# A change to a kernel

A Trainium2 kernel in raw Bass. Each change is traced through the code before it is run; then its result is given, and at the end why.

## The inputs

From the reference program:

~~~python
D_MODEL = 1024
BATCH = 1
SEQ = 2048
DEPTH = 1
DEC_BATCH = 8
DEC_SEQ = 4
PAST_LEN = 16384
PAGE_SIZE = 128
ML_HEADS = 4
ML_DK = D_MODEL // 8
ML_DV = D_MODEL // 8
ML_WIDTH = ML_HEADS * ML_DV
ML_CHUNK = 64
GATE_SOFTCAP = 15.0
SWA_HEADS = 8
SWA_KV_HEADS = 2
SWA_HD = D_MODEL // 16
SWA_GROUP = SWA_HEADS // SWA_KV_HEADS
SWA_WIDTH = SWA_HEADS * SWA_HD
WINDOW = 128
REL_BUCKETS = 32
REL_MAX_DIST = 128
MIX_WIDTH = ML_WIDTH + SWA_WIDTH
D_FF = -(-8 * D_MODEL // (3 * 256)) * 256
ALPHA = (2.0 * DEPTH) ** 0.25
BETA = (8.0 * DEPTH) ** -0.25
LN_EPS = 1e-5
NORM_EPS = 1e-6
NEG_INF = -1e30
IN_SIZES = (ML_HEADS * ML_DK, ML_HEADS * ML_DK, ML_WIDTH, ML_WIDTH, ML_HEADS, ML_HEADS,
            SWA_WIDTH, SWA_KV_HEADS * SWA_HD, SWA_KV_HEADS * SWA_HD)
VALUE_COL_GROUPS = (2, 8)
IN_COLS = sum(IN_SIZES)
kernel_name = "hymba_mlstm_swa_sink_step"
_drawn_inputs = setup_inputs
def setup_inputs(seed: int = 0) -> dict:
    key = jax.random.key(seed)
    ks = jax.random.split(key, 20)
    f32 = jnp.float32
    def nrm(k, shape, s):
        return jax.random.normal(k, shape, f32) * s
    wb = min(WINDOW, PAST_LEN)
    col_scale = jnp.concatenate([jnp.full((n,), BETA if i in VALUE_COL_GROUPS else 1.0, f32)
                                 for i, n in enumerate(IN_SIZES)])
    return {
        "x_prompt": nrm(ks[0], (BATCH, SEQ, D_MODEL), 1.0),
        "x_sample": nrm(ks[1], (DEC_BATCH, DEC_SEQ, D_MODEL), 1.0),
        "state_mlstm_C": nrm(ks[2], (DEPTH, DEC_BATCH, ML_HEADS, ML_DK, ML_DV), 0.05),
        "state_mlstm_n": nrm(ks[3], (DEPTH, DEC_BATCH, ML_HEADS, ML_DK), 0.1),
        "state_mlstm_m": nrm(ks[4], (DEPTH, DEC_BATCH, ML_HEADS), 1.0),
        "cache_swa_k": nrm(ks[5], (DEPTH, DEC_BATCH, wb, SWA_KV_HEADS, SWA_HD), 1.0),
        "cache_swa_v": nrm(ks[6], (DEPTH, DEC_BATCH, wb, SWA_KV_HEADS, SWA_HD), BETA),
        "w_in": nrm(ks[7], (DEPTH, D_MODEL, IN_COLS), D_MODEL ** -0.5) * col_scale,
        "b_igate": nrm(ks[8], (DEPTH, ML_HEADS), 0.1),
        "b_fgate": jnp.linspace(3.0, 6.0, ML_HEADS, dtype=f32)[None] + nrm(ks[9], (DEPTH, ML_HEADS), 0.1),
        "ml_norm_g": 1.0 + nrm(ks[10], (DEPTH, ML_WIDTH), 0.02),
        "swa_sinks": nrm(ks[11], (DEPTH, SWA_HEADS), 0.5),
        "rel_bias": nrm(ks[12], (REL_BUCKETS, SWA_HEADS), 0.1),
        "w_out": nrm(ks[13], (DEPTH, MIX_WIDTH, D_MODEL), BETA * MIX_WIDTH ** -0.5),
        "ln1_g": 1.0 + nrm(ks[14], (DEPTH, D_MODEL), 0.02),
        "ln1_b": nrm(ks[15], (DEPTH, D_MODEL), 0.02),
        "w_ffn_in": nrm(ks[16], (DEPTH, D_MODEL, 2 * D_FF), BETA * D_MODEL ** -0.5),
        "w_ffn_out": nrm(ks[17], (DEPTH, D_FF, D_MODEL), BETA * D_FF ** -0.5),
        "ln2_g": 1.0 + nrm(ks[18], (DEPTH, D_MODEL), 0.02),
        "ln2_b": nrm(ks[19], (DEPTH, D_MODEL), 0.02),
    }
def setup_inputs(seed=0):
    import zlib
    import numpy as np
    out = dict(_drawn_inputs(seed))
    spreads = {}
    factors = {'ml_norm_g': 24.666,
     'swa_sinks': 200.0,
     'rel_bias': 110.453,
     'ln1_g': 7.837,
     'ln1_b': 7.769,
     'ln2_g': 24.083,
     'ln2_b': 23.638}
    for name, (base, spread) in spreads.items():
        noise = np.random.default_rng([zlib.crc32(name.encode()), seed]).standard_normal(out[name].shape)
        drawn = base * np.exp(spread * noise) if base else spread * noise
        out[name] = jnp.asarray(drawn.astype(out[name].dtype))
    for name, factor in factors.items():
        out[name] = (out[name] * factor).astype(out[name].dtype)
    return out
~~~

## The kernel

This version passes the check below. Parts that the changes do not touch are left out, as marked.

~~~python
from contextlib import ExitStack
import numpy as np
import concourse.bass as bass
from concourse import mybir
F32 = mybir.dt.float32
F32R = mybir.dt.float32r
ALU = mybir.AluOpType
ACT = mybir.ActivationFunctionType
AX = mybir.AxisListType
P = 128
D = 1024
KD = D // P
SEQ = 2048
DB, DT = 8, 4
NS = DB * DT
NT = SEQ + NS
NG = 5
TG = NT // NG
TOK = 104
NTT = TG // TOK
# ... lines 21 to 51 left out
assert NG * TG == NT and NTT * TOK == TG
# ... lines 53 to 74 left out
def load_gates(sp, io, t):
    def get(dst, src):
        sp.dma_start(dst, src).then_inc(t["loaded"], 16)
    for i, (n, bias) in enumerate((("gi", "b_ig"), ("gf", "b_fg"))):
        get(t[n][:], bass.AP(tensor=io["gateT"].tensor, offset=i * H * NT, ap=[[NT, H], [C, NC], [1, C]]))
        get(t[n + "_s"][:], io["gateT"][i * H:i * H + H, SEQ:NT])
        get(t["small"][:, i:i + 1], bass.AP(tensor=io[bias].tensor, offset=0, ap=[[1, H], [0, NC], [1, 1]]))
        get(t["small_s"][:, i:i + 1], io[bias])
# ... lines 83 to 101 left out
SPAN = 2 * W
# ... lines 103 to 121 left out
class Stream:
    def __init__(self, nc, io, m):
        self.nc, self.io = nc, io
# ... lines 125 to 146 left out
        last = {2: gate_tile(1), 3: gate_tile(2), 4: gate_tile(3)}.get(v)
# ... lines 148 to 175 left out
    def rest(self, pool, n):
        pool.wait_ge(self.hi_done, n + 1)
        self.nc.gpsimd.tensor_tensor(self.wlo[:, n % 4], self.raw[:, n % 4], self.whi[:, n % 3].bitcast(F32),
                                     ALU.subtract).then_inc(self.lo_done, 1)
# ... lines 180 to 193 left out
    def split_x(self, dve, v, q):
        x, ks = VISITS[v][1], slice(q * XQ, q * XQ + XQ)
        dve.wait_ge(self.x_hi, 4 * v + q + 1)
        self.nc.vector.tensor_tensor(self.xl[x][:, ks], self.xraw[x][:, ks], self.xh[x][:, ks].bitcast(F32),
                                     ALU.subtract).then_inc(self.x_split, 1)
# ... lines 199 to 210 left out
        self.S = {n: m.sem("c_" + n) for n in self.NAMES}
# ... lines 212 to 223 left out
def mixers(nc, io, keep, outs, s_inp, stream, chunks, sample, ps):
    cols, sbias, ident = keep["cols"], keep["sbias"], keep["ident"]
# ... lines 226 to 231 left out
    bias = m.sb("bias", [P, 8, SPAN])
# ... lines 233 to 259 left out
    after = t.sb("after", [1, H, NC])
    before = t.sb("before", [1, H, NC])
# ... lines 262 to 287 left out
    root = w.sb("root", [P, H])
# ... lines 289 to 295 left out
    acc, w01, ce, kd, fb = ps
    heads_out = ce[:, :, 0:258].rearrange("p b (h e) -> p b h e", e=P + 1)
    update = [kd[:, h * 129:h * 129 + 129] for h in range(3)] + [fb[:, 0:129]]
# ... lines 299 to 304 left out
    S, wait = chunks.S, chunks.wait
# ... lines 306 to 317 left out
    def sync(sp):
# ... lines 319 to 347 left out
        for dst, src in ((ident[:], io["c_ident"]), (anti[:], io["c_anti"]), (repl[:], io["c_repl"]), (smask[:], io["c_smask"])):
# ... lines 349 to 408 left out
    def gpsimd(pool):
        def exponents(c):
            pool.wait_ge(rows_in, c * 16 + 16)
            wait(pool, "kw_ready", c - 1)
            nc.gpsimd.tensor_tensor(decay[:], xs[:, :, 0], causal[:].unsqueeze(1).broadcast_to([P, H, C]),
# ... lines 414 to 418 left out
        def open_gate(c):
            wait(pool, "tanh_ready", c)
            nc.gpsimd.tensor_tensor(gate[:], gate[:], ones[:].unsqueeze(2).broadcast_to([P, H, C]), ALU.add).then_inc(S["gate_sum"], 1)
            wait(pool, "gate_sum", c)
            nc.gpsimd.tensor_tensor(gate[:], gate[:], gml[:].unsqueeze(2).broadcast_to([P, H, C]),
# ... lines 424 to 428 left out
        nc.gpsimd.tensor_tensor(glo[:, :, 0:8], graw[:], ghi[:, :, 0:8].bitcast(F32), ALU.subtract).then_inc(g_split, 1)
# ... lines 430 to 438 left out
        for n in range(CUT):
            x.rest(pool, n + 3)
            if n == 6:
                pool.wait_ge(table_in, 16 * 4)
                pool.wait_ge(ga, SROWS)
                nc.gpsimd.tensor_copy(sbias[:, :, 0:P], srow_all[:, 0:P].unsqueeze(1).broadcast_to([P, 2, P])).then_inc(gq, 1)
                for half in range(2):
                    nc.gpsimd.tensor_tensor(sbias[:, half, P:].rearrange("p (b t) -> p b t", t=DT),
                                            smask[:, half].rearrange("p (b t) -> p b t", t=DT),
                                            srow_all[:, P:132].unsqueeze(1).broadcast_to([P, DB, DT]), ALU.add).then_inc(gq, 1)
# ... lines 449 to 460 left out
    def tensor(pe):
# ... lines 462 to 474 left out
        def turn_window(c, r):
            wait(pe, "nmx_ready", c, r // 2 * 2 + 2)
            wait(pe, "p_normed", c, r + 1)
            for gr in range(2):
                for half in range(2):
                    last = pe.transpose(w01[:, r % 2, (2 * gr + half) * W:(2 * gr + half + 1) * W],
                                        pw[:, r % 2, gr, half * W:half * W + W], ident[:])
# ... lines 482 to 490 left out
        def turn(c):
# ... lines 492 to 498 left out
            for h in range(H):
                last = pe.transpose(ce[:, 0, h * C:h * C + C], ring[:, MV + h, place(c)], ident[:])
# ... lines 501 to 505 left out
            for h in range(H):
                last = pe.transpose(kd[:, h * C:h * C + C], ring[:, MK + h, place(c)], ident[:])
            last.then_inc(S["k_turned"], 1)
            wait(pe, "swa_mixed", c - 1)
            pe.transpose(fb[:, 0:P], ring[:, SV, place(c)], ident[:]).then_inc(S["sv_turned"], 1)
# ... lines 511 to 531 left out
        def values(c):
            window_values(c, 1).then_inc(S["swa_out"], 1)
            wait(pe, "hn_ready", c)
            for h in range(H):
                last = pe.transpose(kd[:, h * C:h * C + C], hn[:, h], ident[:])
# ... lines 537 to 540 left out
        for n in range(CUT):
# ... lines 542 to 552 left out
            if n == GATES_AT + 3:
                pe.wait_ge(gd, OWN)
                for i, a in enumerate((b, own)):
                    last = pe.transpose(fb[0:1, i * R:i * R + R], a[:, C - 1:C], ident[0:R, 0:R])
                last.then_inc(gp, 1)
            if n == GATES_AT + 4:
                pe.wait_ge(gd, BEFORE)
                pe.transpose(fb[0:R, 256:257], before[:].rearrange("a h c -> a (h c)"), ident[0:1, 0:1]).then_inc(gp, 1)
            if n == GATES_AT + 6:
                pe.wait_ge(ga, SCALES)
                pe.wait_ge(gd, SAMPLE_X)
                for i, (a, a_s) in enumerate(((u, us), (em, ems))):
                    pe.transpose(kd[:, i * R:i * R + R], a[:], ident[0:R, 0:R])
                    last = pe.transpose(kd[0:NS, 2 * R + i * H:2 * R + i * H + H], a_s[:], ident[0:H, 0:H])
# ... lines 567 to 582 left out
    def scalar(act):
        def window_exp(c, r):
# ... lines 585 to 587 left out
            for gr in range(2):
                a = 2 * r + gr
                last = nc.scalar.activation(pw[:, r % 2, gr, keys], pw[:, r % 2, gr, keys], ACT.Exp, bias=nmx[:, a:a + 1],
# ... lines 591 to 608 left out
        def turned(c):
# ... lines 610 to 616 left out
            for h in range(H):
                last = nc.scalar.activation(decay[:, h], decay[:, h], ACT.Exp, bias=ucol[:, s, 0, h:h + 1])
# ... lines 619 to 623 left out
        def mixed(c):
# ... lines 625 to 628 left out
            for h in range(H):
                last = nc.scalar.activation(hn[:, h], heads_out[:, h // 2, h % 2, 0:P], ACT.Square,
                                            accum_out=ssq[:, h:h + 1])
            last.then_inc(S["ssq_ready"], 1)
        def windows(c):
# ... lines 634 to 637 left out
            nc.scalar.activation(root[:], root[:], ACT.Sqrt).then_inc(S["root_ready"], 1)
# ... lines 639 to 655 left out
        for n in range(CUT):
# ... lines 657 to 661 left out
            if n == 5:
# ... lines 663 to 665 left out
                for i in range(4):
                    act.wait_ge(gp, HANK + i)
                    src = (w01, ce)[i // 2][:, i % 2, :].rearrange("p (h k) -> p h k", k=2 * W)
                    a(nc.scalar.activation(bias[:, 2 * i:2 * i + 2], src, ACT.Copy))
                assert a.k == BIASES
            if n == GATES_AT:
                act.wait_ge(gd, CAPPED_BIAS)
                for pre, small_x, i in ((gi, small, 2), (gf, small, 3), (gis, small_s, 2), (gfs, small_s, 3)):
                    a(nc.scalar.activation(pre[:], pre[:], ACT.Tanh, scale=1 / CAP, bias=small_x[:, i:i + 1]))
# ... lines 675 to 709 left out
    def vector(dve):
# ... lines 711 to 735 left out
        def window_max(v, c, r):
# ... lines 737 to 742 left out
            for gr in range(2):
                a, hd = 2 * r + gr, gr * J + r
                last = nc.vector.tensor_tensor_reduce(
                    pw[:, r % 2, gr, keys], w01[:, gr, (r % 2) * SPAN + keys.start:(r % 2) * SPAN + SPAN], bias[:, hd, keys], 1.0,
# ... lines 747 to 754 left out
        def normalise(v, c, pair):
# ... lines 756 to 759 left out
            v(nc.vector.reciprocal(snk[:, a], snk[:, a]))
            for r in (2 * pair, 2 * pair + 1):
                nc.vector.tensor_tensor(pw[:, r % 2], pw[:, r % 2], snk[:, 2 * r:2 * r + 2].unsqueeze(2).broadcast_to([P, 2, SPAN]),
                                        ALU.mult).then_inc(S["p_normed"], 1)
        def turned(v, c):
# ... lines 765 to 780 left out
            nc.vector.scalar_tensor_tensor(kw[:], kd[:].rearrange("p (h e) -> p h e", e=P), ML_SCALE,
                                           decay[:, :, C - 1:C].broadcast_to([P, H, P]), ALU.mult, ALU.mult).then_inc(S["kw_ready"], 1)
            normalise(v, c, 0)
        def mixed(v, c):
            s = c % 2
            wait(dve, "out_ml", c)
            nc.vector.tensor_copy(den[:].rearrange("p (b h) -> p b h", h=2).unsqueeze(3),
# ... lines 788 to 797 left out
            v(nc.vector.reciprocal(rec[:], rec[:]))
        def windows(v, c):
# ... lines 800 to 803 left out
            v(nc.vector.tensor_tensor(root[:], ssq[:], rec[:], ALU.mult))
            v(nc.vector.tensor_tensor(root[:], root[:], rec[:], ALU.mult))
            nc.vector.tensor_scalar(root[:], root[:], 1.0 / P, NORM_EPS, ALU.mult, ALU.add).then_inc(S["msq_ready"], 1)
            normalise(v, c, 1)
        def normed(v, c):
            wait(dve, "root_ready", c)
            v(nc.vector.reciprocal(root[:], root[:]))
            v(nc.vector.tensor_tensor(rec[:], rec[:], root[:], ALU.mult))
            nc.vector.tensor_tensor(hn[:].rearrange("p (b h) e -> p b h e", h=2), heads_out[:, :, :, 0:P],
                                    rec[:].rearrange("p (b h) -> p b h", h=2).unsqueeze(3).broadcast_to([P, 2, 2, P]),
# ... lines 814 to 832 left out
        for n in range(CUT):
# ... lines 834 to 872 left out
            if n == GATES_AT + 4:
# ... lines 874 to 877 left out
                d(nc.vector.tensor_tensor(gx[:, 0], b[:], run[:], ALU.subtract))
                d(nc.vector.tensor_scalar(gx[:, 1], gx[:, 0], inherited[:, 0:1], None, ALU.add))
                assert d.k == EXPONENTS
                d(nc.vector.tensor_tensor(u[:], gi[:], b[:], ALU.subtract))
                assert d.k == U
                d(nc.vector.tensor_copy(m_end[:], after[:, :, NC - 1]))
            if n == GATES_AT + 5:
# ... lines 885 to 891 left out
                d(nc.vector.tensor_tensor(gxs[:, 0], b_s[:], runs[:], ALU.subtract))
                d(nc.vector.tensor_copy(m_last[:], at_step(runs, DT - 1)))
                d(nc.vector.tensor_tensor(gxs[:, 1].rearrange("h (c t) -> h c t", t=DT),
                                          gxs[:, 0].rearrange("h (c t) -> h c t", t=DT),
                                          m0[:].unsqueeze(2).broadcast_to([H, DB, DT]), ALU.add))
                d(nc.vector.tensor_tensor(us[:], gis[:], b_s[:], ALU.subtract))
# ... lines 898 to 919 left out
        nc.vector.tensor_copy(nlast[:].unsqueeze(2), state[:, :, P:P + 1]).then_inc(dve_s, 1)
# ... lines 921 to 949 left out
class Norm:
    SIGNALS = "summed mean_full centred squared sq_summed var_full root_done rstd_done scaled ready".split()
    def __init__(self, nc, m, keep, mean, var):
        self.nc, self.keep, self.mean, self.var = nc, keep, mean[:, 0:TG], var[:, 0:TG]
        self.total, self.root = m.sb("total", [P, TG]), m.sb("root", [P, TG])
        (self.summed, self.mean_full, self.centred, self.squared, self.sq_summed, self.var_full, self.root_done, self.rstd_done,
# ... lines 956 to 958 left out
    def every_tile(self, a, k=KD):
        return a.unsqueeze(1).broadcast_to([P, k, TG])
    def reduce(self, x, part, of, signal):
        ts = slice(TG // of * part, TG // of * (part + 1))
        ins = self.nc.vector.tensor_reduce(self.total[:, ts], self.over_tiles(x[:, :, ts]), AX.X, ALU.add)
        if part == of - 1:
            ins.then_inc(signal, 1)
    def sum(self, x, part=0, of=1):
        self.reduce(x, part, of, self.summed)
    def sum_squares(self, dve, n, sq, part=0, of=1):
        dve.wait_ge(self.squared, n + 1)
        self.reduce(sq, part, of, self.sq_summed)
    def with_all(self, x, stat, op, part, of, signal):
        ks = slice(KD // of * part, KD // of * (part + 1))
        ins = self.nc.vector.tensor_tensor(x[:, ks], x[:, ks], self.every_tile(stat, KD // of), op)
        if part == of - 1:
            ins.then_inc(signal, 1)
    def centre(self, dve, n, x, part=0, of=1):
        dve.wait_ge(self.mean_full, n + 1)
        self.with_all(x, self.mean, ALU.subtract, part, of, self.centred)
    def invert(self, dve, n, part=0, of=1):
        ts = slice(TG // of * part, TG // of * (part + 1))
        dve.wait_ge(self.root_done, n + 1)
        ins = self.nc.vector.reciprocal(self.var[:, ts], self.root[:, ts])
        if part == of - 1:
            ins.then_inc(self.rstd_done, 1)
    def scale(self, dve, n, x, part=0, of=1):
        dve.wait_ge(self.rstd_done, n + 1)
        self.with_all(x, self.var, ALU.mult, part, of, self.scaled)
    def take_mean(self, pe, n):
        pe.wait_ge(self.summed, n + 1)
        pe.matmul(self.mean, self.keep["mean_of"][:], self.total[:], start=True, stop=True).then_inc(self.mean_full, 1)
    def take_variance(self, pe, n):
        pe.wait_ge(self.sq_summed, n + 1)
        pe.matmul(self.var, self.keep["mean_of"][:], self.total[:], start=True, stop=True).then_inc(self.var_full, 1)
    def square(self, act, n, sq, x, part=0, of=1):
        act.wait_ge(self.centred, n + 1)
        ks = slice(KD // of * part, KD // of * (part + 1))
        ins = self.nc.scalar.activation(sq[:, ks], x[:, ks], ACT.Square)
        if part == of - 1:
            ins.then_inc(self.squared, 1)
    def take_root(self, act, n):
        act.wait_ge(self.var_full, n + 1)
        self.nc.scalar.activation(self.root[:], self.var, ACT.Sqrt, bias=self.keep["eps"][:, 0:1]).then_inc(self.root_done, 1)
    def gain(self, act, n, x, which, lo, hi):
        act.wait_ge(self.scaled, n + 1)
        gb = self.keep["gb"]
        for k in range(lo, hi):
            last = self.nc.scalar.activation(x[:, k], x[:, k], ACT.Identity, scale=gb[:, 2 * which, k:k + 1], bias=gb[:, 2 * which + 1, k:k + 1])
        if hi == KD:
            last.then_inc(self.ready, 1)
def layer_inputs(nc, stream):
    slab = lambda name, at, dt: Store(nc, AHEAD_AT + at).sb(name, [P, KD, P], dt)
    m = Store(nc, HIGH_AT)
    return {
# ... lines 1014 to 1020 left out
        "S": {n: m.sem("l_" + n) for n in
              "consts x_in hi_done lo_done slab_done evac x1_hi x1_split silu_done h_hi h_split".split()},
    }
def tail(nc, io, keep, s_inp, outs, stream, chunks, taken, ahead, norm, ps):
    cols, ident, sbias = keep["cols"], keep["ident"], keep["sbias"]
    x, L = stream, ahead["S"]
    nxt, ah, al = ahead["nxt"], ahead["ah"], ahead["al"]
    LAST = PROJ + 4 * KD - 1
# ... lines 1029 to 1046 left out
    den, rec, ssq, root = (m.sb(n, [NS, H]) for n in ("s_den", "s_rec", "s_ssq", "s_root"))
# ... lines 1048 to 1051 left out
    acc, kv, ho, sc, wi = ps
    norm_at = {"sum": CUT + 1, "mean": CUT + 2, "centre": CUT + 3, "square": CUT + 4, "sum_sq": CUT + 5, "variance": CUT + 7, "scale": CUT + 8, "gain": CUT + 9}
# ... lines 1054 to 1058 left out
    S = {n: m.sem("s_" + n) for n in names}
    sig = {n: m.sem("s_v_" + n) for n in ("expo", "prob", "kw", "nmx", "snk", "wprob", "pt", "den", "msq", "hn", "state", "mixed", "tok", "qb", "qs")}
    def sync(sp):
# ... lines 1062 to 1065 left out
        for n in range(CUT, SLABS):
# ... lines 1067 to 1071 left out
            if n == CUT:
                chunks.done(sp)
                sp.dma_start(nxt[:], io["pre"][0]).then_inc(L["x_in"], 16)
                for i, a in enumerate(("g1", "b1", "g2", "b2")):
                    sp.dma_start(keep["gb"][:, i], io[a]).then_inc(L["consts"], 16)
# ... lines 1077 to 1093 left out
    def gpsimd(pool):
# ... lines 1095 to 1098 left out
        nc.gpsimd.memset(keep["mean_of"][:], 1.0 / D).then_inc(S["zeroed"], 1)
        nc.gpsimd.memset(keep["eps"][:], LN_EPS).then_inc(S["zeroed"], 1)
        for n in range(CUT, SLABS):
            if n + 3 < SLABS:
                x.rest(pool, n + 3)
            for b in range(DB):
                if UPDATES - 2 + b // 2 == n:
# ... lines 1106 to 1110 left out
                    nc.gpsimd.tensor_tensor(kw[:, b % 2], ktok[:], decay[:, :, e:e + 1].broadcast_to([NS, H, P]), ALU.mult).then_inc(sig["kw"], 1)
            for i in range(3):
                if n == FFN_AT + (2, 3, 5)[i]:
                    pool.wait_ge(L["hi_done"], i + 1)
                    nc.gpsimd.tensor_tensor(ahead["wlo"][i][:], ahead["raw"][i][:], ahead["whi"][i][:].bitcast(F32), ALU.subtract).then_inc(L["lo_done"], 1)
    def tensor(pe):
# ... lines 1117 to 1124 left out
        for n in range(CUT, SLABS):
            x.slab(pe, acc, n)
            if n == FIRST:
                chunks.wait(pe, "pt_copied", NC - 1, 4)
                chunks.done(pe)
                for i, a in enumerate((SK, SV)):
                    last = pe.transpose(sc[0:NS, P + i * P:2 * P + i * P], inp[:, a], ident[:])
                for h in range(H):
                    pe.transpose(kv[0:NS, 0, h * P:h * P + P], inp[:, MK + h], ident[:])
                    last = pe.transpose(kv[0:NS, 1, h * P:h * P + P], inp[:, MV + h], ident[:])
# ... lines 1135 to 1158 left out
            if n == TURNED:
                pe.wait_ge(sig["wprob"], 1)
                for half in range(2):
                    pe.transpose(wi[:, half * P:half * P + P], swin[:, half, 0:W], ident[:])
                    last = pe.transpose(wi[0:NS, 256 + half * P:256 + half * P + P], swin[:, half, W:W + NS], ident[:])
                last.then_inc(S["p_turned"], 1)
            if n == OUT:
# ... lines 1166 to 1172 left out
                for h in range(H):
                    last = pe.transpose(wi[:, h * NS:h * NS + NS], hn[:, h], ident[0:NS, 0:NS])
                last.then_inc(S["h_turned"], 1)
            if n == norm_at["mean"]:
# ... lines 1177 to 1187 left out
    def scalar(act):
        a = Steps(act, S["a_done"])
        for n in range(CUT, SLABS):
# ... lines 1191 to 1196 left out
            if n == SCORES:
                act.wait_ge(sig["nmx"], 1)
                for half in range(2):
                    a(nc.scalar.activation(swin[:, half], swin[:, half], ACT.Exp, bias=nmx[:, half:half + 1],
# ... lines 1201 to 1203 left out
            if n == HEADS:
                act.wait_ge(sig["den"], 1)
                for h in range(H):
                    a(nc.scalar.activation(hn[:, h], heads_out[:, h // 2, h % 2, 0:P], ACT.Square, accum_out=ssq[:, h:h + 1]))
            if n == TURNED:
                act.wait_ge(sig["msq"], 1)
                a(nc.scalar.activation(root[:], root[:], ACT.Sqrt))
# ... lines 1211 to 1215 left out
            if n == norm_at["gain"]:
                act.wait_ge(L["consts"], 64)
# ... lines 1218 to 1231 left out
    def vector(dve):
        v = Steps(dve, S["v_done"])
        for n in range(CUT, SLABS):
# ... lines 1235 to 1267 left out
            if n == SCORES:
                dve.wait_ge(taken["state_in"], 16 * STATE_LOADS)
                nc.vector.tensor_copy(state[:, :, P:P + 1], n0[:].unsqueeze(2)).then_inc(sig["state"], 1)
            if n == HEADS:
                dve.wait_ge(S["a_done"], 5)
                v(nc.vector.tensor_tensor(snk[:], snk[:], psums[:], ALU.add))
                v(nc.vector.reciprocal(snk[:], snk[:]))
# ... lines 1275 to 1278 left out
                nc.vector.tensor_copy(den[:].rearrange("p (b h) -> p b h", h=2).unsqueeze(3), heads_out[:, :, :, P:P + 1]).then_inc(sig["den"], 1)
# ... lines 1280 to 1282 left out
                v(nc.vector.reciprocal(rec[:], rec[:]))
                dve.wait_ge(S["a_done"], 9)
                v(nc.vector.tensor_tensor(root[:], ssq[:], rec[:], ALU.mult))
                v(nc.vector.tensor_tensor(root[:], root[:], rec[:], ALU.mult))
                nc.vector.tensor_scalar(root[:], root[:], 1.0 / P, NORM_EPS, ALU.mult, ALU.add).then_inc(sig["msq"], 1)
                v(nc.vector.tensor_scalar(gate[:], gate[:], 1.0, 0.5, ALU.add, ALU.mult))
                v(nc.vector.tensor_tensor(gate[:], gate[:], gml[:].unsqueeze(2).broadcast_to([P, H, NS]), ALU.mult))
            if n == TURNED:
# ... lines 1291 to 1294 left out
                v(nc.vector.reciprocal(root[:], root[:]))
                v(nc.vector.tensor_tensor(rec[:], rec[:], root[:], ALU.mult))
                nc.vector.tensor_tensor(hn[:].rearrange("p (b h) e -> p b h e", h=2), heads_out[:, :, :, 0:P],
                                        rec[:].rearrange("p (b h) -> p b h", h=2).unsqueeze(3).broadcast_to([NS, 2, 2, P]),
# ... lines 1299 to 1320 left out
            if n == HIGH_AT + 1:
                dve.wait_ge(L["x1_hi"], 1)
                nc.vector.tensor_tensor(al[:], nxt[:], ah[:].bitcast(F32), ALU.subtract).then_inc(L["x1_split"], 1)
            for b in range(DB):
                if UPDATES + b // 2 == n:
# ... lines 1326 to 1332 left out
                    else:
                        v(last)
                        nc.vector.tensor_copy(n0[:].unsqueeze(2), state[:, :, P:P + 1]).then_inc(sig["state"], 1)
# ... lines 1336 to 1358 left out
def layer(nc, io, keep, stream, ahead, norm, chunk_outs, updated, ps):
    SUM, MEAN, CENTRE, SQUARE, SUM_SQ, VARIANCE, ROOT, SCALE, GAIN, STORE = 0, 2, 2, 3, 4, 6, 6, 7, 8, 10
    LAST = NG - 1
    NORMS = 1 + 2 * LAST
    raw4, wlo4, whi3, nxt, raw_in, S = (ahead[n] for n in ("raw", "wlo", "whi", "nxt", "raw_in", "S"))
    def memory(name, at, shape):
        return Store(nc, at).sb(name, shape), Store(nc, at).sb(name + "_r", shape, F32R)
    lows = [(lo, hi, memory(f"low{lo}", LOW_AT + lo * TILE, [P, hi - lo, TG])) for lo, hi in ((0, 44), (44, 64), (64, LOW))]
    def low(a, b, rounded=False):
        lo, _, t = next(x for x in lows if x[0] <= a < x[1])
        return t[rounded][:, a - lo:b - lo]
# ... lines 1370 to 1380 left out
    acc = (ps[3], ps[4], ps[0][0], ps[0][1])
    bank = lambda i: acc[i % 4][:, 0:TG]
    m = Store(nc, 0)
    y_out, parts_done, moved, y_done, corrected, mean_read, centred_rest = (
        m.sem("l_" + n) for n in "y_out parts_done moved y_done corrected mean_read centred_rest".split())
# ... lines 1386 to 1390 left out
    def h_hi(area, a, b):
        return low(a, b, True) if area == "A" else high_r[:, a:b]
    def h_lo(area, a, b, rounded=True):
        if area == "A":
            return low(KF + a, KF + b, rounded)
        return low(44 + a, 44 + b, rounded) if b <= 20 else (high_r if rounded else high)[:, 2 + a:2 + b]
    H_PIECES = ((0, 4), (4, 8), (8, 12), (12, 16), (16, 20), (20, 22))
    BLOCKS = ("B11", "T1", "T2", "B21", "T3", "T4", "B22")
    def block(r, n):
        if n < 3:
            return low(64 + 4 * n, 68 + 4 * n), low(64 + 4 * n, 68 + 4 * n, True)
        n -= 3
        if r == 2:
            return low(4 * n, 4 * n + 4), low(4 * n, 4 * n + 4, True)
        if n < 5:
            return low(44 + 4 * n, 48 + 4 * n), low(44 + 4 * n, 48 + 4 * n, True)
# ... lines 1407 to 1439 left out
    LATE = {17: (7, "sum"), 18: (7, "mean"), 19: (7, "sum_sq"), 20: (7, "variance"), 21: (7, "scale"), 22: (8, "sum"), 23: (8, "mean"),
            24: (8, "sum_sq"), 25: (8, "variance"), 26: (8, "scale")}
    PARTS = [(name, i, of) for name, of in (("sum", 4), ("mean", 1), ("centre", 2), ("square", 2), ("sum_sq", 4), ("variance", 1), ("invert", 2),
                                            ("scale", 4), ("gain", 4), ("store", 1)) for i in range(of)]
    def pair_norm(j, name):
        if name == "P5" and j >= 1:
            return 2 * (j - 1)
        return 2 * (j - 2) + 1 if name == "P1" and j >= 2 else None
    def pair_part(j, name):
        at = pair_norm(j, name)
        return PARTS[at] if at is not None and at < len(PARTS) else (None, None, None)
    NORM = {
        1: (low(44, 52), low(64, 72), 0, 1, 2), 2: (low(52, 60), low(64, 72), 0, 2, 3),
        3: (low(44, 52), low(64, 72), 0, 3, 4), 4: (low(52, 60), low(64, 72), 0, 4, 5),
        5: (low(14, 22), low(34, 42), 1, 0, 10),
        6: (high[:, 14:22], low(56, 64), 1, 1, 15),
        7: (high[:, 0:8], high[:, 8:16], 1, 2, 18), 8: (low(64, 72), low(55, 63), 1, 3, 18),
    }
# ... lines 1458 to 1464 stand in the diff
        eng.wait_ge(chunk_outs["st_out"], 32)
        eng.wait_ge(chunk_outs["kv_out"], 32)
        for i in range(STAGES):
            eng.wait_ge(stream.stage_out[i], len(range(i, NG * KD, STAGES)) * 16)
    def through(eng, step):
        eng.wait_ge(S["slab_done"], step + 1)
    def pair_steps():
        out = [(0, 0, "P1")]
        for j in range(KF):
            out += [(0, j + 1 if name == "P1" else j, name) for name in ORDER if j < KF - 1 or name != "P1"]
        return [(n, j, name) for n, (_, j, name) in enumerate(out)]
    def sync(sp):
        def load_half(r, i):
            place, _ = loaded[r, "half", i]
            t, k = divmod(i, 2)
            sp.dma_start(half[half_place(r, i)[0]][0][:], io["w2"][2 * (t % KD) + k]).then_inc(raw_in[place], 16)
        def load_unit(r, j, k):
            sp.dma_start(raw4[unit(r, j)[k]][:], io["wB"][KD + 2 * j + k]).then_inc(raw_in[unit(r, j)[k]], 16)
# ... lines 1483 to 1509 left out
        def halves(r, n):
            for i in range(n):
# ... lines 1512 to 1521 left out
                    load_unit(r + 1, 1, 1)
                staged_here = not (r == 2 and i >= HALVES)
                if i % 2 and staged_here:
                    store_tile(r, i // 2)
                if i % 2 == 0 and staged_here:
                    if i == 0:
                        if r:
                            store_hidden(r, KF - 1)
                            sp.wait_ge(hb_out, 16 * KF * r)
                    load_residual(r, i // 2)
                if r and i == 0:
                    area = AREAS[r][1]
                    sp.dma_start(h_lo(area, 0, 20, False), io["hb"][:, 0:20]).then_inc(hb_in, 16)
                    sp.dma_start(h_lo(area, 20, 22, False), io["hb"][:, 20:22]).then_inc(hb_in, 16)
                if r < 2 and i == X_AT_HALF[r + 1]:
                    sp.wait_ge(x1_out, 16 * NG)
                    load_pair(r + 1)
                if r == 2 and i == HALVES:
                    sp.wait_ge(stage_out, 16 * staged(2, KD))
# ... lines 1541 to 1546 stand in the diff
        sp.dma_start(io["x1"][0], nxt[:]).then_inc(x1_out, 16)
        for n in range(IN):
            through(sp, n)
            if n + 4 < IN:
                sp.dma_start(raw4[n % 4][:], io["wB"][KD + n + 4]).then_inc(raw_in[n % 4], 16)
            if n == 0:
                memory_free(sp)
                sp.wait_ge(updated, DB + 1)
                load_norm(1)
            if n == 6:
                load_norm(2)
            for k in (3, 4):
                if n == 10 * (k - 1) - 3:
                    sp.wait_ge(x1_out, 16 * (k - 1))
                    load_norm(k)
            if n > 1 and n % 10 == 1:
                store_norm(n // 10)
            if n == IN - 3:
                load_half(0, 0)
# ... lines 1566 to 1593 left out
            halves(r, 2 * HALVES)
        for k in range(KD):
            sp.wait_ge(y_done, k + 1)
            sp.dma_start(io["y"][k, :, LAST * TG:NT], last_x[:, k]).then_inc(y_out, 16)
        sp.wait_ge(y_out, 16 * (LAST + KD))
    def gpsimd(pool):
        def rest(lo, raw, hi, step):
            pool.wait_ge(S["hi_done"], step + 1)
            nc.gpsimd.tensor_tensor(lo, raw, hi.bitcast(F32), ALU.subtract).then_inc(S["lo_done"], 1)
        def halves(r, n):
            for i in range(n):
                a, b = half_place(r, i)
                rest(half[a][1][:], half[a][0][:], half[b][1][:], half_step(r, i))
        for n in range(3, IN):
            rest(wlo4[n % 4][:], raw4[n % 4][:], whi3[n % 3][:], n)
        halves(0, HALVES)
        for r in (1, 2):
            for n, j, name in pair_steps():
                pool.wait_ge(adds, 4 * ((r - 1) * KF + j) + (3 if name == "P1" else 4))
# ... lines 1613 to 1621 stand in the diff
            place, n = loaded[key]
            act.wait_ge(raw_in[place], n)
        def round_half(r, i):
            a, b = half_place(r, i)
            is_loaded((r, "half", i))
            if r == 0 and i < 2:
                act.wait_ge(norm.sq_summed, 5)
            if r and i == 0:
                through(act, product_step(r, KF - 1, "P1"))
            if r and i == 1:
                through(act, product_step(r, KF - 1, "P2"))
            if i == 2:
                through(act, half_step(r, 0) - 1)
            if i == 3:
                if r:
                    act.wait_ge(combines, combined(r, KF - 1, "HB"))
                    act.wait_ge(hb_out, 16 * KF * r)
                else:
                    act.wait_ge(S["h_split"], KF)
# ... lines 1641 to 1689 left out
        def pair_norms(r, name, part, of):
            k = 4 + r
            x, sq, which, _, _ = NORM[k]
            if name == "square":
                norm.square(act, k, sq, x, part, of)
            if name == "variance":
                norm.take_root(act, k)
            if name == "gain":
                norm.gain(act, k, x, which, part * KD // of, (part + 1) * KD // of)
        def late_norms(i):
# ... lines 1700 to 1703 left out
            if at == "mean":
# ... lines 1705 to 1748 left out
                if name == "P4":
                    round_hidden(r, j)
                if name == "P1":
                    copy_m1(r, j)
                if name == "P3":
                    open_gate(r, j, "GATE_B", u4)
                if n + 4 < PRODUCTS:
                    round_block(r, n + 4)
                pair_norms(r, *pair_part(j, name))
                if (j, name) == (KF - 1, "P2"):
                    round_half(r, 0)
                if (j, name) == (KF - 1, "P7"):
                    round_half(r, 1)
                if (j, name) == (KF - 1, "P3"):
                    round_half(r, 2)
            halves(r, 2 * HALVES)
        x = last_x
        for a, (lo, hi) in enumerate(((0, 4), (4, 7), (7, 8))):
# ... lines 1767 to 1776 stand in the diff
    def tensor(pe):
        def products(to, step, hi, lo, xs, first, last):
            pe.wait_ge(S["hi_done"], step + 1)
            for c, (xh, xl) in enumerate(xs):
                pe.matmul(to, hi[:, c], xh, start=(first and c == 0), stop=False)
                pe.matmul(to, hi[:, c], xl, start=False, stop=False)
            pe.wait_ge(S["lo_done"], step + 1)
            for c, (xh, xl) in enumerate(xs):
                ins = pe.matmul(to, lo[:, c], xh, start=False, stop=(last and c == len(xs) - 1))
            ins.then_inc(S["slab_done"], 1)
        def norms(n):
            k, at = norm_step(n)
            if k is None:
                return
            if at == MEAN:
                norm.take_mean(pe, k)
            if at == VARIANCE:
                norm.take_variance(pe, k)
        def pair_norms(r, name, part, of):
            if name == "mean":
# ... lines 1797 to 1799 left out
        def late_norms(i):
            k, at = LATE.get(i, (None, None))
            if at == "mean":
# ... lines 1803 to 1805 left out
        def halves(r, n):
            for i in range(n):
# ... lines 1808 to 1828 left out
                if r == 2 and i == n - 2:
                    norm.take_mean(pe, NORMS)
# ... lines 1831 to 1840 left out
            norms(n)
        halves(0, HALVES)
        for r in (1, 2):
            steps = list(pair_steps())
            for n, j, name in steps:
                if n == 0:
                    pe.wait_ge(S["x1_split"], 1 + 7 * r)
                if n < 4:
                    pe.wait_ge(S["evac"], evacuated(r - 1, 4 + n if r == 1 else 12 + (n + 2) % 4))
                else:
                    _, i, was = steps[n - 4]
                    if was == "P1":
                        pe.wait_ge(copies, copied(r, i, "M1"))
                    else:
                        pe.wait_ge(combines, combined(r, i, {"P5": "U4", "P6": "U2", "P2": "GATE_A", "P7": "U3", "P4": "UP_A", "P3": "GATE_B"}[was]))
                x = operand[name]
                xh, xl = block(r, HI_AT[x])[1], block(r, LO_AT[x])[1]
                products(bank(n), base(r) + n, blocks_hi[:, n % 4], weights(r, j, name, True), [(xh[:, k], xl[:, k]) for k in range(KD // 2)],
                         True, True)
# ... lines 1860 to 1872 stand in the diff
            through(dve, 2 * j + 1)
            if j:
                dve.wait_ge(S["h_split"], j)
            nc.vector.tensor_tensor(hbuf, silu[j % 2], bank(2 * j + 1), ALU.mult).then_inc(S["evac"], 2)
            dve.wait_ge(S["evac"], 2 * j + 2)
            hh = h_hi("A", j, j + 1)[:, 0]
            nc.vector.tensor_copy(hh, hbuf).then_inc(S["h_hi"], 1)
            dve.wait_ge(S["h_hi"], j + 1)
            nc.vector.tensor_tensor(h_lo("A", j, j + 1)[:, 0], hbuf, hh.bitcast(F32), ALU.subtract).then_inc(S["h_split"], 1)
        def sum_blocks(r, j):
            gate, up = (raw4[i] for i in unit(r, j))
            a11, a21, a22 = gate[:, 0:4], up[:, 0:4], up[:, 4:8]
            s1, s2 = sums[:, 0], sums[:, 1]
            done = 4 * ((r - 1) * KF + j)
            for k in range(2):
                place, n = loaded[r, "unit", j, k]
                dve.wait_ge(raw_in[place], n)
            if j:
# ... lines 1891 to 1895 left out
            nc.vector.tensor_tensor(s2, s1, a11, ALU.subtract).then_inc(adds, 1)
            nc.vector.tensor_tensor(a21, a11, a21, ALU.subtract).then_inc(adds, 1)
        def last_sum(r, j):
# ... lines 1899 to 1902 left out
            nc.vector.tensor_tensor(s4, a12, s2, ALU.subtract).then_inc(adds, 1)
        def hidden(r, j, name):
# ... lines 1905 to 1922 left out
            if name == "P4":
# ... lines 1924 to 1932 left out
                signal(nc.vector.tensor_tensor(h_lo(area, j, j + 1)[:, 0], u2, hh.bitcast(F32), ALU.subtract))
# ... lines 1934 to 1937 left out
        def add(r, t):
            through(dve, half_step(r, 2 * t + 1))
            if r == 2 and t >= KD:
                x = last_x[:, t - KD]
# ... lines 1942 to 1962 left out
        def pair_norms(r, name, part, of):
            k = 4 + r
            x, sq, which, _, there = NORM[k]
            if name == "sum":
                dve.wait_ge(S["x_in"], 16 * there)
                norm.sum(x, part, of)
            if name == "centre":
                norm.centre(dve, k, x, part, of)
            if name == "sum_sq":
                norm.sum_squares(dve, k, sq, part, of)
            if name == "invert":
                norm.invert(dve, k, part, of)
            if name == "scale":
                norm.scale(dve, k, x, part, of)
        def late_norms(i):
# ... lines 1978 to 1984 left out
            if at == "mean":
# ... lines 1986 to 1991 left out
        def tokens(r, i):
            raw = {n: block(r, LO_AT[n])[0] for n in BLOCKS}
            b12, done = block(r, HI_AT["T4"])[0], 4 * (r - 1)
            if i == 1:
                dve.wait_ge(S["x_in"], 16 * X_IN[r])
                nc.vector.tensor_tensor(raw["T1"], b12, raw["B11"], ALU.subtract).then_inc(t_made, 1)
                dve.wait_ge(t_made, done + 1)
                nc.vector.tensor_tensor(raw["T2"], raw["B22"], raw["T1"], ALU.subtract).then_inc(t_made, 1)
            if i == 2:
                nc.vector.tensor_tensor(raw["T3"], raw["B22"], b12, ALU.subtract).then_inc(t_made, 1)
                dve.wait_ge(t_made, done + 2)
                nc.vector.tensor_tensor(raw["T4"], raw["B21"], raw["T2"], ALU.subtract).then_inc(t_made, 1)
            if 3 <= i < 10:
                n = BLOCKS[i - 3]
                dve.wait_ge(S["x1_hi"], 1 + 7 * (r - 1) + i - 2)
                nc.vector.tensor_tensor(block(r, LO_AT[n])[1], raw[n], block(r, HI_AT[n])[1].bitcast(F32),
                                        ALU.subtract).then_inc(S["x1_split"], 1)
        def move(lo, hi):
            nc.vector.scalar_tensor_tensor(x[:, lo:hi], norm.every_tile(norm.mean, hi - lo), -KD / (KD - 1), x[:, lo:hi],
                                           ALU.mult, ALU.add).then_inc(moved, 1)
        def add_squares(to, a, b, k):
            nc.vector.tensor_tensor(to, last_squares[:, a], last_squares[:, b], ALU.add).then_inc(parts_done, 1)
            dve.wait_ge(parts_done, k)
        def halves(r, n):
            for i in range(n):
# ... lines 2017 to 2021 left out
                if r and 2 <= i < 2 + len(H_PIECES):
# ... lines 2023 to 2025 left out
                    nc.vector.tensor_tensor(h_lo(area, a, b), h_lo(area, a, b, False), h_hi(area, a, b).bitcast(F32),
                                            ALU.subtract).then_inc(S["h_split"], 1)
                if r < 2:
                    tokens(r + 1, i - X_AT_HALF[r + 1])
# ... lines 2030 to 2036 left out
        halves(0, HALVES)
        for r in (1, 2):
            for n, j, name in pair_steps():
                hidden(r, j, name)
                if name == "P6" and j + 1 < KF:
                    sum_blocks(r, j + 1)
                if name == "P7" and j + 1 < KF:
                    last_sum(r, j + 1)
                pair_norms(r, *pair_part(j, name))
            halves(r, 2 * HALVES)
        x = last_x
        dve.wait_ge(S["evac"], evacuated(2, 2 * KD - 2))
        norm.sum(x[:, 0:KD - 1])
        dve.wait_ge(norm.mean_full, NORMS + 1)
        move(0, 4)
        move(4, 7)
        dve.wait_ge(norm.squared, NORMS + 1)
        add_squares(last_squares[:, 0:2], slice(0, 2), slice(2, 4), 1)
        add_squares(part, 0, 1, 2)
# ... lines 2056 to 2076 stand in the diff
    io["gateT"] = nc.dram_tensor("gateT", [8, NT], F32, kind="Internal").ap()
    io["xsT"] = nc.dram_tensor("xsT", [H, 2, NT], F32, kind="Internal").ap()
    io["ext"] = nc.dram_tensor("ext", [8, HJ], F32, kind="Internal").ap()
    io["mixT"] = nc.dram_tensor("mixT", [8, P, NT], F32, kind="Internal").ap()
    io["pre"] = nc.dram_tensor("pre", [NG, P, KD, TG], F32, kind="Internal").ap()
    io["x1"] = nc.dram_tensor("x1", [NG, P, KD, TG], F32, kind="Internal").ap()
    io["z"] = nc.dram_tensor("z", [NG, P, KD, TG], F32, kind="Internal").ap()
    io["hb"] = nc.dram_tensor("hb", [P, KF, TG], F32, kind="Internal").ap()
    with ExitStack() as ctx:
        psum = lambda name, shape: ctx.enter_context(nc.psum_tensor(name, shape, F32))
        ps = ([psum(f"acc{i}", [P, 512]) for i in range(2)], psum("w01", [P, 2, 512]), psum("ce", [P, 2, 512]), psum("kd", [P, 512]), psum("fb", [P, 512]))
        m = Store(nc, BASE)
        keep = {
            "mean_of": m.sb("mean_of", [P, P]),
            "eps": m.sb("eps", [P, 1]),
            "gb": m.sb("gb", [P, 4, KD]),
            "ident": m.sb("ident", [P, P]),
            "cols": m.sb("cols", [P, NC + 1, 2 * H]),
            "sbias": m.sb("sbias", [P, 2, P + NS]),
# ... lines 2096 to 2102 left out
        norm = Norm(nc, Store(nc, NORM_AT), keep, ps[1][:, 0], ps[1][:, 1])
        first = mixers(nc, io, keep, outs, s_inp, stream, chunks, sample, ps)
        second, updated = tail(nc, io, keep, s_inp, outs, stream, chunks, sample, ahead, norm, ps)
        third = layer(nc, io, keep, stream, ahead, norm, outs, updated, ps)
# ... lines 2107 to 2128 left out
def constants():
# ... lines 2130 to 2141 left out
    return {
        "c_ident": eye, "c_anti": eye[::-1], "c_onehot": onehot,
# ... lines 2144 to 2153 left out
def layout(a):
# ... lines 2155 to 2177 left out
    out.update({
        "sinks": sinks[heads].reshape(1, 8),
        "sink_col": np.broadcast_to(sinks.reshape(1, 2, 1, J), (4, 2, DT, J)).reshape(P, 1),
# ... lines 2181 to 2199 left out
    io = {n: nc.dram_tensor("in_" + n, a.shape, F32, kind="ExternalInput").ap() for n, a in arrays.items()}
# ... lines 2201 to 2213 left out
~~~

## The check

Each version is built for the chip and then run in the instruction-level simulator with its race detector on. The run must end, and the outputs must be finite and agree with the reference within bounds. A version can fail by a data race, a semaphore race, a deadlock, NaN or inf, wrong values, a read of memory that it has not written, or a refusal by the build. The simulator fills memory that was never written with NaN and refuses most reads of bytes that still belong to an earlier tile.

## Change 1, to the kernel above

~~~diff
--- before.py
+++ after.py
@@ -1458,7 +1458,12 @@
     X_IN = {1: 9, 2: 14}
     X_AT_HALF = {1: 2, 2: 16}
     last_x, last_squares = high[:, 16:24], low(44, 52)
-    part, mean_sq, mean_copy = (low(i, i + 1)[:, 0] for i in (52, 53, 54))
+    part, spread, mean_copy = (low(i, i + 1)[:, 0] for i in (52, 53, 54))
+    by_token = lambda i: low(73, 74)[0:TOK, 0, i * NTT:(i + 1) * NTT]
+    mean_sq, corrected_var, inverse = (by_token(i) for i in range(3))
+    every = low(73, 74)[0:TOK, 0, 16:16 + P]
+    ident = low(72, 73)[:, 0, 0:P]
+    mean_by_token, var_by_token = (ps[2][0:TOK, i, 0:NTT] for i in range(2))
     def memory_free(eng):
         eng.wait_ge(ahead["sample_stored"], 4 * 16)
         eng.wait_ge(ahead["state_stored"], 2 * 16)
@@ -1541,6 +1546,8 @@
                     load_norm(7)
                     load_norm(8)
                     sp.dma_start(last_x, io["x1"][LAST]).then_inc(S["x_in"], 16)
+                if r == 2 and i == 5:
+                    sp.dma_start(ident, io["c_ident"]).then_inc(S["consts"], 16)
                 if r == 2 and i in (23, 28):
                     store_norm(7 if i == 23 else 8)
         sp.wait_ge(norm.ready, 1)
@@ -1613,9 +1620,10 @@
                 rest(weights(r, j, name, True), weights(r, j, name, False), blocks_hi[:, n % 4], base(r) + n)
             halves(r, 2 * HALVES)
         x = last_x
+        nc.gpsimd.memset(every, 1.0).then_inc(centred_rest, 1)
         pool.wait_ge(mean_read, 2)
         pool.wait_ge(moved, 3)
-        for k in range(4, KD):
+        for k in range(2, KD):
             nc.gpsimd.tensor_tensor(x[:, k], x[:, k], mean_copy, ALU.subtract).then_inc(centred_rest, 1)
     def scalar(act):
         def is_loaded(key):
@@ -1767,10 +1775,11 @@
             act.wait_ge(moved, a + 1)
             nc.scalar.activation(last_squares[:, lo:hi], x[:, lo:hi], ACT.Square).then_inc(norm.squared, 1)
         act.wait_ge(norm.mean_full, NORMS + 2)
-        nc.scalar.activation(mean_sq, norm.mean, ACT.Square).then_inc(mean_read, 1)
         nc.scalar.activation(mean_copy, norm.mean, ACT.Copy).then_inc(mean_read, 1)
+        act.wait_ge(norm.mean_full, NORMS + 3)
+        nc.scalar.activation(mean_sq, mean_by_token, ACT.Square).then_inc(mean_read, 1)
         act.wait_ge(corrected, 1)
-        nc.scalar.activation(norm.root[:], norm.root[:], ACT.Sqrt, bias=keep["eps"][:, 0:1]).then_inc(norm.root_done, 1)
+        nc.scalar.activation(corrected_var, corrected_var, ACT.Sqrt, bias=keep["eps"][0:TOK, 0:1]).then_inc(norm.root_done, 1)
         for k in range(KD):
             act.wait_ge(norm.scaled, NORMS + k + 1)
             nc.scalar.activation(x[:, k], x[:, k], ACT.Identity, scale=keep["gb"][:, 2, k:k + 1], bias=keep["gb"][:, 3, k:k + 1]).then_inc(y_done, 1)
@@ -1860,13 +1869,21 @@
                 pair_norms(r, *pair_part(j, name))
             halves(r, 2 * HALVES)
         mean_of = keep["mean_of"][:]
-        pe.wait_ge(parts_done, 4)
-        pe.matmul(norm.var, mean_of, part, start=True, stop=False)
-        pe.matmul(norm.var, mean_of, norm.total[:], start=False, stop=False)
+        tokens = lambda x, i: x[:, i * TOK:(i + 1) * TOK]
+        pe.wait_ge(parts_done, 5)
         pe.wait_ge(moved, 3)
         pe.matmul(norm.mean, mean_of, last_x[:, KD - 1], start=True, stop=True).then_inc(norm.mean_full, 1)
+        for i in range(NTT):
+            last = pe.matmul(mean_by_token[:, i:i + 1], tokens(last_x[:, KD - 1], i), mean_of[:, 0:1], start=True, stop=True)
+        last.then_inc(norm.mean_full, 1)
         pe.wait_ge(norm.squared, NORMS + 3)
-        pe.matmul(norm.var, mean_of, last_squares[:, KD - 1], start=False, stop=True).then_inc(norm.var_full, 1)
+        pe.wait_ge(parts_done, 6)
+        for i in range(NTT):
+            last = pe.matmul(var_by_token[:, i:i + 1], tokens(norm.total[:], i), mean_of[:, 0:1], start=True, stop=True)
+        last.then_inc(norm.var_full, 1)
+        pe.wait_ge(centred_rest, 1)
+        pe.wait_ge(norm.rstd_done, NORMS + 2)
+        pe.matmul(norm.var, every, spread[0:TOK], start=True, stop=True).then_inc(norm.var_full, 1)
     def vector(dve):
         def gated(j):
             dve.wait_ge(S["silu_done"], j + 1)
@@ -2056,21 +2073,29 @@
         dve.wait_ge(norm.squared, NORMS + 2)
         add_squares(last_squares[:, 4], 4, 5, 3)
         add_squares(norm.total[:], 4, 6, 4)
+        nc.vector.tensor_tensor(norm.total[:], norm.total[:], part, ALU.add).then_inc(parts_done, 1)
         add(2, 2 * KD - 1)
         dve.wait_ge(S["evac"], evacuated(2, 2 * KD - 1))
         move(7, 8)
-        dve.wait_ge(mean_read, 1)
+        dve.wait_ge(norm.squared, NORMS + 3)
+        dve.wait_ge(parts_done, 5)
+        nc.vector.tensor_tensor(norm.total[:], norm.total[:], last_squares[:, KD - 1], ALU.add).then_inc(parts_done, 1)
+        dve.wait_ge(mean_read, 2)
         dve.wait_ge(norm.var_full, NORMS + 1)
-        nc.vector.tensor_tensor(norm.root[:], norm.var, mean_sq, ALU.subtract).then_inc(corrected, 1)
-        dve.wait_ge(mean_read, 2)
-        nc.vector.tensor_tensor(x[:, 0:4], x[:, 0:4], norm.every_tile(norm.mean, 4), ALU.subtract).then_inc(norm.centred, 1)
+        nc.vector.tensor_tensor(corrected_var, var_by_token, mean_sq, ALU.subtract).then_inc(corrected, 1)
         dve.wait_ge(norm.root_done, NORMS + 1)
-        nc.vector.reciprocal(norm.var, norm.root[:]).then_inc(norm.rstd_done, 1)
+        nc.vector.reciprocal(inverse, corrected_var).then_inc(norm.rstd_done, 1)
         dve.wait_ge(norm.rstd_done, NORMS + 1)
+        dve.wait_ge(S["consts"], 16 * 5)
+        nc.vector.tensor_tensor(spread[0:TOK].rearrange("p (i t) -> p i t", t=TOK),
+                                ident[0:TOK, 0:TOK].unsqueeze(1).broadcast_to([TOK, NTT, TOK]),
+                                inverse.unsqueeze(2).broadcast_to([TOK, NTT, TOK]), ALU.mult).then_inc(norm.rstd_done, 1)
+        nc.vector.tensor_tensor(x[:, 0:2], x[:, 0:2], norm.every_tile(norm.mean, 2), ALU.subtract).then_inc(norm.centred, 1)
+        dve.wait_ge(norm.var_full, NORMS + 2)
         dve.wait_ge(norm.centred, NORMS + 1)
         for k in range(KD):
-            if k >= 4:
-                dve.wait_ge(centred_rest, k - 3)
+            if k >= 2:
+                dve.wait_ge(centred_rest, k)
             nc.vector.tensor_tensor(x[:, k], x[:, k], norm.var, ALU.mult).then_inc(norm.scaled, 1)
     return sync, gpsimd, tensor, scalar, vector
 def bass_hymba_step(nc, io):
~~~

### Trace

1. Hunks in order.
 - Names: slot 53 becomes `spread`. Slot 73 holds `mean_sq` (columns 0–3), `corrected_var` (4–7), `inverse` (8–11) and `every` (16–143), all on 104 partitions. Slot 72 holds `ident`. `mean_by_token` and `var_by_token` are four columns each in banks 0 and 1 of `ps[2]`, the `ce` tensor.
 - sync: one DMA of `c_ident` at r = 2, i = 5, adding 16 to `S["consts"]`.
 - gpsimd: a memset of `every` that counts on `centred_rest`; the subtract loop now starts at k = 2.
 - scalar: `mean_copy` comes first, then the square of the per-token mean; the root is on [104, 4].
 - tensor: eight one-column matmuls and one spreading matmul; `mean_full` gains 2, `var_full` gains 2.
 - vector: two more `total` adds, the per-token correction, `spread`, the centring of tiles 0–1, new `centred_rest` thresholds.

2. Shapes. NT = 2048 + 32 = 2080, TG = 416, TOK = 104, NTT = 4. A slot is 416 columns wide, so `16 + P` = 144 fits and the four ranges of slot 73 do not overlap. Does slot 73 exist? `block` returns `low(64 + 4 * n, 68 + 4 * n)` for n = 2, that is 72 to 76, so the third area reaches at least 76. Slots 72 and 73 each lie in one area.

3. Who else uses slots 72 and 73? In the printed lines, the third block of each round (72–75) does. `NORM[8]` uses 64–71 and 55–62, `NORM[7]` is in `high`, and `last_squares` is 44–51. The placements of the residual and stage tiles are left out. During the halves of round 1, block slots 64–75 are filled for round 2.

4. Is the `ident` DMA after the last product of round 2 that reads slot 72? Sync reaches i = 5 after `store_tile(2, 0)`, `(2, 1)` and `(2, 2)`, since `staged_here` holds for small i. `store_tile`'s body is left out, but it stores tiles that `add` makes after `through(dve, half_step(r, 2 * t + 1))`, a step that PE counts after every product of the round. MATMULs complete in program order by the Trainium skill's TensorE page, so the block reads are over. Nothing printed contradicts this order.

5. Is the memset of `every` after those reads? Pool has passed `halves(2, ...)`, each step waiting for `hi_done`. ACT rounds half 2 only after `through(act, half_step(r, 0) - 1)`, the end of all products. The memset therefore follows them. ACT's `mean_sq` and DVE's `corrected_var` come later still.

6. `consts`: tail issues four DMAs, 64. The new one makes 80, and `dve.wait_ge(S["consts"], 16 * 5)` needs all five whole. `L` and `S` are the same dictionary. ACT's earlier wait for 64 is in tail, long before the fifth DMA is issued. The DMA completes fully before `ident` is read.

7. Squares. `add_squares` waits after each count, so `part` (sq 0–3) is ready at 2 and `total` (sq 4–6) at 4. The new add gives `total` = sq 0–6 at count 5. After move(7, 8), DVE waits `squared` NORMS + 3 (ACT's third square) and `parts_done` 5, then adds sq 7: count 6. PE reads `total` only after 6. The earlier PE read of `total`, in `take_mean(pe, NORMS)`, ended before `mean_full` NORMS + 1, which DVE awaited.

8. Could the wait order make a cycle? PE waits `parts_done` 5, which DVE reaches before its final `add`, and `moved` 3, which needs only products PE has already issued. PE then issues the means; ACT's square of tile 7 needs `moved` 3 alone; DVE adds it to make 6; PE forms the variance; DVE corrects; ACT takes the root; DVE inverts and spreads to `rstd_done` NORMS + 2; PE spreads to `var_full` NORMS + 2; DVE scales. Pool's `mean_read` 2 needs only the means. No edge goes back.

9. One-column matmuls: lhsT [128, 104], rhs `mean_of[:, 0:1]` [128, 1], output [104, 1] in PSUM, all fp32. For i = 0, tokens 0–103 go to column 0; for i = 3, tokens 312–415 to column 3. Each has `start=True`, which by the Trainium skill's PSUM page clears bits over the bank but not data. Does that spoil earlier columns? None accumulates later, so columns 0–2 keep their values. The one increment on the fourth covers the rest by program order.

10. PSUM banks. `acc` in the layer is `ps[3]`, `ps[4]` and the two of `ps[0]`; the norm uses `ps[1]`; no printed line of the layer uses `ce`. ACT reads `ce` bank 0 after `mean_full` NORMS + 3, while PE writes bank 1. DVE reads bank 1 after `var_full` NORMS + 1. In `w01`, ACT's copy of `norm.mean` is over at `mean_read` 1 and DVE's read of it waits for 2. PE writes `norm.var` in the other bank while DVE may read bank 0. The last readers of `norm.var` were DVE's scalings, earlier in DVE's order than the rise of `rstd_done` that PE awaits. No bank is shared at once.

11. Counters. `mean_full` is NORMS + 1 after the take in `halves`; the full-mean matmul makes + 2, the token means + 3, matching ACT. `centred_rest`: memset 1, tile 2 gives 2, tile 4 gives 4, tile 7 gives 7; DVE waits for exactly k. PE's wait for 1 needs the memset. Each counter is raised by one engine in order, so no wait can be met by a different increment.

12. Pool now writes tiles 2 and 3 as well. Is another engine still on them? DVE's move is covered by `moved` 3, and ACT's squares precede `mean_copy` on a strict FIFO. PE's reads of tile 7 for the token means precede `mean_full` NORMS + 3, hence `mean_read` 2. DVE centres only tiles 0–1, disjoint from Pool's. `mean_copy` is written before `mean_read` 1.

13. Arithmetic. After the moves, tiles 0–6 sum to zero, so the mean of tile 7 over D is the whole remaining mean, per token in `mean_by_token`. Mean square less its square is the variance, with eps added by the ACT bias. `spread[p, i, t]` = ident[p, t] · inverse[p, i]; a column of ones times it gives inverse[t, i] at column 104·i + t on all 128 partitions, the layout of `tokens`. Only partitions 0–103 of `spread` and `every` are read, and all are written. `ident` holds an identity since `c_ident` is `eye`.

14. Operand rules and same-engine order. The correction has one PSUM input, `var_by_token`; `mean_sq` is in SBUF. The memset and Pool's subtracts stay in SBUF. ACT's in-place root waits for `corrected`; the reciprocal for `root_done`; the spread for `rstd_done` NORMS + 1; the first multiply for `centred` NORMS + 1 and `var_full` NORMS + 2. Every dependent read has its wait. `spread` at slot 53 was already a scratch place at this point, and its writer follows all half products.

15. No fault is found in the printed lines. The riskiest new access is the `ident` DMA into slot 72, closed by the stores of finished tiles before i = 5, whose wait is in a left-out body. The next is PE's read of `every`, closed by `pe.wait_ge(centred_rest, 1)`. The forecast is that the check is passed, with the remaining doubt on the unseen layout of slots 72 and 73.

Verdict before the run: it passes the check (chance of passing: 84 in 100).

### Result

The version passed the check. It also gave the right result on a Trainium2 chip.

## Why change 1 passed

A near version failed with a data race:

~~~text
RaceCondition: Single-core race (core 0)
WRITE(high_188) without proper synchronization with prior op READ(high_188) which is PE instruction #12260, but this WRITE is only synchronized with PE instructions through #12259.
Prior Instruction I-17942 :  PE Matmult out=[dt.float32@ce_set:[[1024, 104], [1, 1]]] in=[dt.float32@mean_of_49_set:[[128, 128], [1, 1]], dt.float32@high_188_set+9568:[[9984, 128], [1, 104]]] start_tensor_calc=True stop_tensor_calc=True tile_size=(128, 128) tile_position=(0, 0) 
[cut]
~~~

From that version to this one:

~~~diff
--- before.py
+++ after.py
@@ -1622,5 +1622,5 @@
         x = last_x
         nc.gpsimd.memset(every, 1.0).then_inc(centred_rest, 1)
-        pool.wait_ge(mean_read, 1)
+        pool.wait_ge(mean_read, 2)
         pool.wait_ge(moved, 3)
         for k in range(2, KD):
~~~

The riskiest place is Pool's in-place subtract on `x[:, k]`, which now starts at k = 2 and rewrites `last_x` up to tile 7. PE reads tile 7 in two groups: the full mean into `norm.mean`, then four one-column matmuls, `tokens(last_x[:, KD - 1], i)`, into `mean_by_token`. The line that keeps this right is `pool.wait_ge(mean_read, 2)`. ACT raises `mean_read` to 1 after `mean_copy`, which only needs `mean_full` NORMS + 2, the first matmul. It raises it to 2 after `mean_sq`, which waits for `mean_full` NORMS + 3, posted by the last one-column matmul.

The near version waited for 1. Its message names a `WRITE(high_188)` ordered with PE only through #12259, against PE #12260, a read of `high_188` at +9568. A row is 9984 elements, or 24 slots of 416; tile 7 is slot 23, which starts at element 9568. So #12260 is the i = 0 token matmul, writing `ce`, and #12259 is likely the full-mean matmul just before it. The message does not print the writer; it is likely Pool's subtract at k = 7. The rule, from the message and code: the write must be ordered after the last PE read.

The trace in hindsight. The forecast was right. Step 12 decided it: it lists PE's token reads of tile 7 and closes them by `mean_full` NORMS + 3, "hence `mean_read` 2", exactly the threshold the near version lowered. Step 15 ranked another access as riskiest, the `ident` DMA, though step 12's wait was the one a run shows to break. Steps 3, 4 and 15 rested on the left-out placements and the body of `store_tile`; step 4 also took the reads of slot 72 as finished from `half_step` ordering not printed in full. The pass settles the doubt on slots 72 and 73 for the simulator's checker, and the separate chip run gave the right result.

To carry over. When a change adds a second group of PE reads of a tile that another engine later overwrites in place, check that the overwriter's semaphore threshold is reached only after the last of those reads, not after the first group.
